# A change to a kernel

A Trainium2 kernel in raw Bass. Each change is traced through the code before it is run; then its result is given, and at the end why.

## The inputs

From the reference program:

~~~python
D_MODEL = 1024
BATCH = 1
SEQ = 2048
DEPTH = 1
D_MIX = D_MODEL
D_A = D_MIX // 4
D_B = D_MIX // 4
D_C = D_MIX // 2
A_HEADS = 4
A_HEAD_DIM = D_A // A_HEADS
SGU_CHUNK = 128
CONV_WIDTH = 31
C_HEADS = 4
C_HEAD_DIM = D_C // C_HEADS
HGRN_CHUNK = 64
LN_EPS = 1e-5
DEEPNORM_ALPHA = (2 * DEPTH) ** 0.25
DEEPNORM_BETA = (8 * DEPTH) ** -0.25
SPLIT_SIZES = (D_A, D_A, D_A, D_B, D_B, D_B, D_C, D_C, D_C, D_C)
D_IN = 3 * D_A + 3 * D_B + 4 * D_C
_first_inputs = first_inputs
_narrow_inputs = first_inputs
D_MIX_2 = D_MODEL
POOL_WINDOWS = (2, 4, 8, 16)
N_POOL_GROUPS = len(POOL_WINDOWS)
POOL_WIDTH = D_MIX_2 // 4
POOL_GROUP = POOL_WIDTH // N_POOL_GROUPS
DIFF_WIDTH = D_MIX_2 // 2
DIFF_HEAD_DIM = 64
DIFF_HEADS = DIFF_WIDTH // (2 * DIFF_HEAD_DIM)
SB_WIDTH = D_MIX_2 - POOL_WIDTH - DIFF_WIDTH
SB_HEAD_DIM = 64
SB_HEADS = SB_WIDTH // SB_HEAD_DIM
D_IN_2 = POOL_WIDTH + 3 * DIFF_WIDTH + 3 * SB_WIDTH
D_FF = -(-(8 * D_MODEL) // (3 * 256)) * 256
Q_BLOCK = 128
def setup_inputs(seed=0):
    out = dict(first_inputs(seed))
    for name, value in second_inputs(seed + 1).items():
        if name != "x":
            out[name + "_2"] = value
    return out
def setup_inputs(seed=0):
    import zlib
    import numpy as np
    out = dict(_drawn_inputs(seed))
    spreads = {}
    factors = {'lam_q2_2': 64.0, 'lam_k2_2': 64.0}
    for name, (base, spread) in spreads.items():
        noise = np.random.default_rng([zlib.crc32(name.encode()), seed]).standard_normal(out[name].shape)
        drawn = base * np.exp(spread * noise) if base else spread * noise
        out[name] = __import__('jax').numpy.asarray(drawn.astype(out[name].dtype))
    for name, factor in factors.items():
        out[name] = (out[name] * factor).astype(out[name].dtype)
    return out
~~~

## The kernel

This version passes the check below. Parts that the changes do not touch are left out, as marked.

~~~python
from contextlib import ExitStack
import concourse.bass as bass
import numpy as np
from concourse import mybir
F32 = mybir.dt.float32
F32R = mybir.dt.float32r
BF16 = mybir.dt.bfloat16
U8 = mybir.dt.uint8
ALU = mybir.AluOpType
ACT = mybir.ActivationFunctionType
AX = mybir.AxisListType
D = 1024
SUB = 512
NT = SUB // 128
KB = D // 128
DFF = 2816
NF = DFF // 128
# ... lines 18 to 25 left out
PV = {}
# ... lines 27 to 34 left out
T_A, T_B, T_C, T_E, T_F = 0, 28, 36, 56, 64
# ... lines 36 to 47 left out
class Queue:
# ... lines 49 to 51 left out
    def do(self, fn, ns):
        self.now += ns
        s = Step(self, fn, self.now)
        self.items.append(s)
        return s
# ... lines 57 to 63 left out
    def wait(self, *steps):
        for s in steps:
            if s is not None:
                s.wanted = True
                self.now = max(self.now, s.end + 60)
                self.items.append((s,))
# ... lines 70 to 75 left out
    def play(self, e):
        seen = {}
        for s in self.items:
            if isinstance(s, tuple):
                s = s[0]
                sem = s.slot.sem if s.slot is not None else s.queue.sem
                if seen.get(id(sem), 0) < s.value:
# ... lines 83 to 95 left out
    return ap.tensor.name.startswith("bank")
# ... lines 97 to 99 left out
class Weaver:
    def __init__(self, pe):
        self.pe, self.lanes, self.ev = pe, [], {}
        self.share, self.budget, self.last = 0.6, 0.0, 0.0
    def add(self, gen, light=False):
        self.lanes.append(Lane(gen, self.pe.now, light))
# ... lines 106 to 116 left out
    def ready(self):
# ... lines 118 to 156 left out
class Region:
    def __init__(self, halves):
        self.halves = halves
        self.ready, self.free = [()] * 4, [()] * 4
    def pair(self, j, part):
        return self.halves[j // 2][:, j % 2, part, :, :].rearrange("p a n -> p (a n)")
    def block(self, k, part):
        j = k // 2
        return self.halves[j // 2][:, j % 2, part, k % 2, :]
def build(nc, x_t, x_n, wts, pv, rows, sgu_wt, sgu_bb, masks, pool_w, out, n_sub, dump=None):
    T = n_sub * SUB
    ctx = ExitStack()
    with ctx:
        def sem(name):
            return ctx.enter_context(nc.semaphore(name))
        pe, act, dve, pool, sp = (Queue(sem(n)) for n in ("s_pe", "s_act", "s_dve", "s_pool", "s_sp"))
        W = Weaver(pe)
        ev = W.ev
# ... lines 175 to 179 left out
        def load(name, out_ap, in_ap):
            s = slot(name)
            sp.wait(s.last)
            return sp.dma(out_ap, in_ap, s)
        def sb(name, shape, dt=F32, stack=ctx):
            return stack.enter_context(nc.sbuf_tensor(name, shape, dt))
        NRAW, NSLOT = 3, 4
        NW = NRAW - 1
# ... lines 188 to 193 left out
        raw = [sb(f"raw{i}", [128, 1024]) for i in range(NRAW)]
# ... lines 195 to 199 left out
        ident = pvt[:, PV["ident"]]
        def place(*sets):
            size = [sum(-(-(int(np.prod(shape[1:])) * (1 if dt == U8 else 4)) // 32) * 32 for _, shape, dt in a)
                    for a in sets]
            got = {}
            largest = size.index(max(size))
            for a in sets[:largest] + sets[largest + 1:]:
                with ExitStack() as st:
                    for name, shape, dt in a:
                        got[name] = sb(name, shape, dt, st)
            for name, shape, dt in sets[largest]:
                got[name] = sb(name, shape, dt)
            return got
        def two(name, shape, dt=F32, n=2):
            return [(f"{name}{i}", shape, dt) for i in range(n)]
        m = place([("Ub", [128, 2, 16 + SUB], F32)], two("GS", [128, SUB]))
        Ub, GS = m["Ub"], [m["GS0"], m["GS1"]]
        m = place([("R", [128, NT, D], F32)],
                  two("QS", [128, SUB], F32, 4) + two("PT", [128, 16 + SUB]))
# ... lines 219 to 229 stand in the diff
                  + [x for n in ("Fb", "Kb", "Qb", "Gb", "Sb", "Tb") for x in two(n, [128, SUB])]
                  + [("Ib", [128, NT, SUB], F32), ("St", [128, 4, 128], F32)] + two("SS", [128, 3, 128])
                  + [("Hc", [128, 2, HALO + SUB], F32), ("acc", [128, 2, SUB], F32), ("sg", [128, SUB], F32),
                     ("BG", [128, 2, SUB], F32), ("Vb", [128, NT, 256], F32), ("UG", [128, 2, SUB], F32),
                     ("uu", [128, SUB], F32), ("uc", [128, NT, 256], F32),
                     ("gb", [128, 2, D], F32)] + two("XS", [128, D]),
                  two("KS", [128, 2048], F32R, 3) + [("DQ", [128, 4, SUB], F32R),
                   ("P0", [128, 2048], F32), ("P1", [128, 2056], F32), ("P2", [128, 2048], F32)] + two("TP", [128, SUB])
                  + two("OR", [128, NT, 128]) + [("PY", [128, SUB], F32), ("PY2", [128, 128], F32), ("DV", [128, 16, 128], F32),
                   ("gf", [128, D], F32)]
# ... lines 240 to 249 left out
        bank = [ctx.enter_context(nc.psum_tensor(f"bank{i}", [128, 512], F32)) for i in range(8)]
        def dram(name, shape, dt=F32):
            return nc.dram_tensor(name, shape, dt, kind="Internal").ap()
        Yd = dram("Yd", [n_sub, 4, 128, 2, SUB])
        X1d = dram("X1d", [T, D])
        Y2d = dram("Y2d", [n_sub, 4, 128, 2, SUB])
# ... lines 256 to 258 left out
        def mm(o, a, b, start, stop):
            n, w = width(b), width(a)
            ns = 0.42 * (max(n, 2 * w) if b.dtype == F32R else 4 * max(n, w) if b.dtype == F32 else n) + 2
            return pe.do(lambda e: e.matmul(o, a, b, start=start, stop=stop, skip_group_check=True), ns)
# ... lines 263 to 265 left out
        def actv(o, i, f, **kw):
            ns = 0.84 * width(i) + 190 + (91 if "accum_out" in kw else 0)
            if f not in (ACT.Copy, ACT.Square, ACT.Identity) and f != table["now"]:
                table["now"] = f
                ns += 1280
            return act.do(lambda e: e.activation(o, i, f, **kw), ns)
        def tt(o, a, b, op, q=None):
            q = q or dve
            return q.do(lambda e: e.tensor_tensor(o, a, b, op), 2.1 * width(o) + 60 if q is pool else 1.04 * width(o) + 70)
        def ts(o, a, s1, s2, op0, op1=None, **kw):
            ns = (1.04 if in_psum(a) or "accum_out" in kw else 0.8) * width(o) + 80
            if op1 is None:
                return dve.do(lambda e: e.tensor_scalar(o, a, s1, s2, op0, **kw), ns)
            return dve.do(lambda e: e.tensor_scalar(o, a, s1, s2, op0, op1, **kw), ns)
        def stt(o, a, s, b, op0, op1, **kw):
            return dve.do(lambda e: e.scalar_tensor_tensor(o, a, s, b, op0, op1, **kw), 1.04 * width(o) + 130)
        def pcol(name, j=0):
            return pvt[:, PV[name].start + j:PV[name].start + j + 1]
# ... lines 284 to 287 left out
        def cols(n):
            if small_at[0] + n > 256:
                small_at[0] = 0
            a = small_at[0]
            small_at[0] += n
            return small[:, a:a + n]
        def rstd(out_ap, var_ap, scale, eps_ap, after):
            act.wait(*after)
            a = actv(out_ap, var_ap, ACT.Sqrt, scale=scale, bias=eps_ap)
            dve.wait(a)
            return dve.do(lambda e: e.reciprocal(out_ap, out_ap), 6.3 * width(out_ap) + 70)
        raw_free = [None] * NRAW
        def fetch(i, src, stored=()):
            sp.wait(raw_free[i], *stored)
            return load(f"raw{i}", raw[i][:, :], src)
        def split(i, d, hi, lo, free=(), q=None):
            act.wait(d, *free)
            a = actv(hi, raw[i][:, :], ACT.Copy)
            q = q or pool
            q.wait(a, d, *free)
            b = tt(lo, raw[i][:, :], hi.bitcast(F32), ALU.subtract, q)
            raw_free[i] = b
            return a, b
        order = []
        for s in range(n_sub + 1):
            if s < n_sub:
                order += list(range(T_A, T_A + N_A - 6))
            if s > 0:
                order += list(range(T_B, T_B + N_B))
            if s < n_sub:
                order += list(range(T_A + N_A - 6, T_A + N_A))
            if s > 0:
                order += list(range(T_C, T_C + N_C))
        for s in range(n_sub):
            order += list(range(T_E, N_TILES))
        w_made, w_taken, w_loaded = [0], [0], []
        w_ready, w_used = {}, {}
        def make(upto):
            while w_made[0] < min(upto, len(order)):
                j = w_made[0]
                used = w_used.get(j - NSLOT)
                assert j < NSLOT or used is not None
                while len(w_loaded) < min(j + NW, len(order)):
                    n = len(w_loaded)
                    w_loaded.append(fetch(n % NW, wts[order[n]]))
                w_ready[j] = split(j % NW, w_loaded[j], whi[j % NSLOT][:, :], wlo[j % NSLOT][:, :], (used,),
                                   dve if j < NSLOT else pool)
                w_made[0] += 1
        def take(n, expect):
            j = w_taken[0]
            assert order[j] == expect, (order[j], expect)
            make(j + n)
            w_taken[0] += n
            for i in range(n):
                pe.wait(*w_ready[j + i])
            return list(range(j, j + n))
        for j in range(4):
            d = fetch(NW, x_t[0, j])
            if j == 0:
                for n in range(NW):
                    w_loaded.append(fetch(n, wts[order[n]]))
            Z[1].ready[j] = split(NW, d, Z[1].pair(j, 0), Z[1].pair(j, 1), q=dve)
            if j == 0:
                make(2)
        make(NSLOT)
        c_pv = load("c_pv", pvt[:, :], pv)
        c_rows = load("c_rows", gb[:, :, :], rows[:, 0:2 * D].rearrange("p (a n) -> p a n", a=2))
        c_sgug = load("c_sgug", sgug[:, :, :], rows[:, 3 * D:3 * D + 512].rearrange("p (a n) -> p a n", a=2))
        c_sguw = load("c_sguw", sguw[:, :, :], sgu_wt)
        c_sgub = load("c_sgub", sgub[:, :, :], sgu_bb)
        mask_in = Ib[:, :, :].rearrange("p a n -> p (a n)")[:, 0:7 * 128].rearrange("p (a n) -> p a n", a=7)
        a = load("c_mask", mask_in, masks)
        act.wait(a)
        c_mask = actv(lmask[:, :, :], mask_in, ACT.Copy)
        pool.do(lambda e: e.memset(eps_t[:, 0:1], LN_EPS), 200)
        pool.do(lambda e: e.memset(eps_t[:, 1:2], EPS), 200)
        pool.do(lambda e: e.memset(St[:, :, :], 0.0), 200)
# ... lines 365 to 367 left out
        ln_eps, rms_eps = eps_t[:, 0:1], eps_t[:, 1:2]
# ... lines 369 to 404 left out
        bank_free = {i: None for i in range(8)}
        gemm_banks = [0, 1]
        def next_bank():
            return bank_free[gemm_banks[n_bank[0] % len(gemm_banks)]]
        def gemm_bank():
            i = gemm_banks[n_bank[0] % len(gemm_banks)]
            n_bank[0] += 1
            pe.wait(bank_free[i])
            return i
        def fm(tile, z, o):
            j, = tile
            hi, lo = whi[j % NSLOT], wlo[j % NSLOT]
            for k in range(KB):
                c = slice(128 * k, 128 * k + 128)
                pe.wait(*z.ready[k // 2])
                mm(o, hi[:, c], z.block(k, 0), k == 0, False)
                mm(o, hi[:, c], z.block(k, 1), False, False)
                w_used[j] = mm(o, lo[:, c], z.block(k, 0), False, k == KB - 1)
                if k % 2:
# ... lines 424 to 450 stand in the diff
            yield [next_bank()] + [x for r in z.ready for x in r]
            b = gemm_bank()
            yield from fm(tile, z, bank[b][:, :])
            bank_free[b] = evac(bank[b][:, :], w_used[tile[0]])
        def last_used():
            return w_used[w_taken[0] - 1]
        def split_into(z, j, src, stored=()):
            d = fetch(NW, src, stored)
            yield [d]
            z.ready[j] = split(NW, d, z.pair(j, 0), z.pair(j, 1), z.free[j])
        def split_x(s, z):
            for j in range(4):
                yield from split_into(z, j, x_t[s, j])
                yield [z.ready[j][1]]
        def to(dst, f, key, after=(), eng=None):
            def evac(b, m):
                act.wait(m, *after)
                a = actv(dst, b, f)
                ev[key] = a
                return a
            return evac
        def phase_a(s):
            z = Z[0 if s else 1]
            n = [T_A]
            def blk(evac):
                yield from fm_block(n[0], z, evac)
                n[0] += 1
            def pair(evac):
                yield from tm_pairs(n[0], z, evac)
                n[0] += 2
            if s > 0:
                yield ("o read", s - 1, 0)
                yield ("o read", s - 1, 1)
            for c in range(2):
                def evac(b, p, m, c=c):
                    act.wait(m, c_mask, ev.get(("o read", s - 1, 0)), ev.get(("o read", s - 1, 1)))
                    a = actv(Ib[:, 2 * p:2 * p + 2, 256 * c:256 * c + 256],
                             b[:, :].rearrange("p (a n) -> p a n", a=2), ACT.Copy)
                    ev["i", s, c, p] = a
                    return a
                yield from pair(evac)
            for hp in range(2):
                if hp == 1:
                    if s > 0:
                        yield from phase_b(s - 1)
                    yield ("y stored", s, 0)
                elif s > 0:
                    yield ("y stored", s - 1, 1)
                prev = ev.get(("y stored", s, 0) if hp else ("y stored", s - 1, 1))
                prev = prev or ()
# ... lines 501 to 512 left out
                for j in range(2):
                    yield from blk(to(sg[:, :], ACT.Sigmoid, ("glu", s, j),
                                      tuple(prev) + (ev.get(("h", s, 0)) if j else None,)))
                    def evac(b, m, j=j):
                        dve.wait(m, ev["glu", s, j], ev.get(("halo", s - 1)), c_zero)
                        a = tt(Hc[:, j, HALO:HALO + SUB], b, sg[:, :], ALU.mult)
                        ev["h", s, j] = a
                        return a
# ... lines 521 to 529 left out
                def evac(b, p, m):
                    act.wait(m, *prev)
                    a = actv(Vb[:, 2 * p:2 * p + 2, :], b[:, :].rearrange("p (a n) -> p a n", a=2),
                             ACT.Gelu_apprx_tanh)
                    ev["v", s, p] = a
                    return a
                yield from pair(evac)
                for j in range(2):
                    def evac(b, m, j=j):
                        act.wait(m, ev.get(("ug", s, 0)) if j else ev.get(("ug", s - 1, 1)))
                        a = actv(uu[:, :], b, ACT.Gelu_apprx_tanh)
                        dve.wait(a, ev["ag", s, j])
                        ev["ug", s, j] = tt(UG[:, j, :], UG[:, j, :], uu[:, :], ALU.mult)
                        return a
# ... lines 544 to 548 left out
        def hgrn(s, hp):
            S4 = [b[:, :].rearrange("p (c t) -> p c t", c=NT) for b in (bank[2], bank[3])]
            A = [bank[2], bank[3]]
            B = [bank[4], bank[5]]
            free = ev.get(("hgrn banks",), [None] * 4)
            id4 = bc(ident, NT)
            scored = [None, None]
            for j in range(2):
# ... lines 557 to 562 left out
                pe.wait(ev["k", j], ev["q", s, hp, j], free[j])
# ... lines 564 to 568 left out
            for L in (0,) + LEVELS:
                ready = [None, None]
                for j in range(2):
# ... lines 572 to 595 left out
                    if L < 64:
                        yield [ready[j], merged]
                        pe.wait(ready[j], merged)
# ... lines 599 to 604 left out
            for j in range(2):
                h = 2 * hp + j
                yield [ev["ops", j], free[j]]
                pe.wait(ev["ops", j], free[j])
# ... lines 609 to 613 left out
            for j in range(2):
                h = 2 * hp + j
                yield [ev["kT", j], ev["i", s, hp, 0], ev["i", s, hp, 1], free[2 + j]]
                pe.wait(ev["kT", j], ev["i", s, hp, 0], ev["i", s, hp, 1], free[2 + j])
# ... lines 618 to 623 left out
            for c in range(NT - 1):
                for j in range(2):
                    h = 2 * hp + j
                    t = slice(128 * c, 128 * c + 128)
                    src = St[:, h, :] if c == 0 else SS[j][:, c - 1, :]
                    dve.wait(ev["dS", j], ev.get(("St", h)) if c == 0 else states[j][-1])
                    states[j].append(stt(SS[j][:, c, :], src, tot[j][:, c:c + 1], B[j][:, t], ALU.mult, ALU.add))
            for j in range(2):
                h = 2 * hp + j
                yield [ev["S", j], ev["kT", j], ev.get(("St", h)), *states[j]]
                pe.wait(ev["S", j], ev["kT", j], ev.get(("St", h)), *states[j])
# ... lines 635 to 646 left out
            for j in range(2):
                ss = cols(4)
                act.wait(ev["o", j])
                for c in range(NT):
                    a = actv(Fb[j][:, 128 * c:128 * c + 128], A[j][:, 128 * c:128 * c + 128], ACT.Square,
                             accum_out=ss[:, c:c + 1])
# ... lines 653 to 660 left out
            stored = []
            for j in range(2):
                h = 2 * hp + j
                yield [ev["on", j], free[2 + j]]
                pe.wait(ev["on", j], free[2 + j])
# ... lines 666 to 678 left out
        def conv(s):
# ... lines 680 to 695 left out
            done = []
            cn = acc[:, :, :].rearrange("p a n -> p (a n)").rearrange("p (c n) -> p c n", c=NT)
            for p in range(2):
                yield [a, ev.get(("bank6",))]
                pe.wait(a, ev.get(("bank6",)))
# ... lines 701 to 704 left out
                act.wait(m, ev.get(("uc read",)))
# ... lines 706 to 708 left out
            for c in range(NT):
                dve.wait(done[c // 2])
# ... lines 711 to 720 left out
            stored = []
# ... lines 722 to 737 left out
        def sgu(s):
# ... lines 739 to 758 left out
            stored = []
            for j in range(2):
                yield [x, ev.get(("bank7",))]
                pe.wait(x if j == 0 else None, ev.get(("bank7",)), c_tril)
# ... lines 763 to 769 left out
                y = tt(uc2[:, :].rearrange("p (c t) -> p c t", c=NT), b3, bc(sgub[:, j, :], NT), ALU.add)
                ev["bank7",] = y
                dve.wait(y)
                x = y = tt(UG[:, j, :], UG[:, j, :], uc2[:, :], ALU.mult)
                sp.wait(y)
                stored.append(load(f"ya{j}", Yd[s, 0, :, j, :], UG[:, j, :]))
                ev["Y", s, j] = stored[-1]
# ... lines 777 to 783 stand in the diff
                yield (key, s, 2 * j + 1)
                yield from split_into(z, j, src[s, j].rearrange("p a n -> p (a n)"),
                                      (ev[key, s, 2 * j], ev[key, s, 2 * j + 1]))
                ev[key, "split", s, j] = True
                yield [z.ready[j][1]]
        def rows_of(x, s):
# ... lines 790 to 796 stand in the diff
                yield [next_bank()]
                b = gemm_bank()
                if k == 0:
                    pe.wait(*ready)
                for c in range(NT):
                    m = tr(bank[b][:, 128 * c:128 * c + 128], src[:, c, 128 * k:128 * k + 128])
                act.wait(m, *z.free[k // 2])
                a = actv(z.block(k, 0), bank[b][:, :], ACT.Copy, scale=pcol(gname, k))
                dve.wait(a)
                bank_free[b] = stt(z.block(k, 1), bank[b][:, :], pcol(gname, k), z.block(k, 0).bitcast(F32),
                                   ALU.mult, ALU.subtract)
                z.ready[k // 2] = (a, bank_free[b])
                yield
            ev["src read",] = m
        def phase_b(s):
# ... lines 812 to 818 stand in the diff
                dst = R[:, 2 * p:2 * p + 2, 256 * cg:256 * cg + 256]
                a = stt(dst, dst, ALPHA, b[:, :].rearrange("p (a n) -> p a n", a=2), ALU.mult, ALU.add)
                ev["r", s, p] = a
                if cg == 3:
                    W.add(post_norm(s, p), True)
                return a
            yield from out_proj(T_B, z, evac)
            z.free = [(last_used(),)] * 4
            ev["B done", s] = True
        def post_norm(s, p):
            st, mv, rs, nm, ss, r2 = cols(24), cols(4), cols(2), cols(2), cols(2), cols(2)
            for q in range(2):
                c = 2 * p + q
                dve.wait(ev["r", s, p])
                for h in range(2):
                    x = dve.do(lambda e, q=q, c=c, h=h: e.bn_stats(
                        st[:, 12 * q + 6 * h:12 * q + 6 * h + 6], R[:, c, 512 * h:512 * h + 512]), 600)
# ... lines 836 to 843 left out
            steps = []
            if p:
                yield ("hn", s, 0)
            for q in range(2):
# ... lines 848 to 853 left out
                dve.wait(x, slot(f"x1{q}").last, ev.get(("xs read", q)))
# ... lines 855 to 862 left out
            for q in range(2):
                c = 2 * p + q
                act.wait(x, *steps)
# ... lines 866 to 872 left out
        def phase_c(s):
            tsl = slice(SUB * s, SUB * s + SUB)
# ... lines 875 to 883 left out
            def kq(dst, e_, key):
                def evac(b, m):
                    i = 2 * (nqs[0] % 2)
                    nqs[0] += 1
                    hi, lo = QS[i], QS[i + 1]
                    act.wait(m, src_read, slot(f"qs{i}").last)
                    a = actv(hi[:, :].bitcast(F32R), b, ACT.Copy)
                    dve.wait(a, slot(f"qs{i + 1}").last)
                    x = tt(lo[:, :].bitcast(F32R), b, hi[:, :], ALU.subtract)
                    sp.wait(a)
                    u = load(f"qs{i}", dst(e_, 0), hi[:, :])
                    sp.wait(x)
                    v = load(f"qs{i + 1}", dst(e_, 1), lo[:, :])
                    ev[key, s, e_] = (u, v)
                    return x
                return evac
            def vv(e_, both):
                def evac(b, p, m):
                    i = nqs[0] % 2 * 2
                    nqs[0] += 1
                    st = QS[i]
                    act.wait(m, src_read, slot(f"qs{i}").last, slot(f"qv{i}").last)
                    a = actv(st[:, :], b[:, :], ACT.Copy)
                    sp.wait(a)
                    sv = st[:, :].rearrange("p (a n) -> p a n", a=2)
                    t = NT * s + 2 * p
                    u = load(f"qs{i}", Vd[e_, :, t:t + 2, :], sv[:, :, 0:128])
                    v = load(f"qv{i}", Vd[e_ + 1, :, t:t + 2, :], sv[:, :, 128:256])
                    for x in range(2):
                        ev[("V", s, e_ + x)] = ev.get(("V", s, e_ + x), ()) + (u, v)
                    return a
                return evac
            n = [T_C]
            for j in range(2):
                def evac(b, m, j=j):
                    act.wait(m, ev.get(("pool read", s - 1, j)), ev.get(("halo2", s - 1)), c_zero)
                    ev["u", s, j] = actv(Ub[:, j, 16:], b, ACT.Copy)
                    return ev["u", s, j]
# ... lines 922 to 942 left out
        def pooling(s):
            n = 16 + SUB
            for j in range(2):
                u, t0, t1 = Ub[:, j, :], PT[0], PT[1]
                dve.wait(ev["u", s, j], ev["src read",], ev.get(("pool mm",)), slot("y2p").last)
                steps = [(slice(0, 128), t0, u, 1)]
# ... lines 949 to 952 left out
                for r, dst, src, w in steps:
                    lo = 2 * w - 1
# ... lines 955 to 967 left out
                pe.wait(x, ev.get(("bank7",)), c_poolw)
# ... lines 969 to 977 left out
            ev["halo2", s] = pool.do(lambda e: e.tensor_copy(Ub[:, :, 0:16], Ub[:, :, SUB:SUB + 16]), 200)
# ... lines 979 to 1010 left out
        def scores(i, half, qt, n, which, ready, use):
# ... lines 1012 to 1014 left out
            for c, w in enumerate(ws):
# ... lines 1016 to 1018 left out
                pe.wait(*sc_free[b - 2], *(ready if c == 0 else ()))
# ... lines 1020 to 1027 left out
        def apply_v(src, base, n, v_ap, o_ap, ready, v_ready, after_group):
# ... lines 1029 to 1043 left out
            for gi, g in enumerate(groups):
# ... lines 1045 to 1047 left out
                pe.wait(*tp_free[x], *(ready if gi == 0 else ()))
# ... lines 1049 to 1074 left out
        def diff_front(P, pn, qt, n, k, qd, which, l0):
# ... lines 1076 to 1078 left out
            for r in range(2):
                got = []
                def use(o, at, w, c, m, r=r, got=got):
                    dve.wait(m, *live[names[r]])
                    y = ts(B[r][:, at:at + w], o, -SCALE, None, ALU.mult, ALU.min,
                           accum_out=mn[:, 4 * r + c:4 * r + c + 1])
# ... lines 1085 to 1126 left out
        def attention():
# ... lines 1128 to 1136 left out
            def get(i, what):
                if i < len(heads) and (i, what) not in kq_of and known(*heads[i], "KQ"):
                    kq_of[i, what] = (load_q(*heads[i], what[1]) if what[0] == "q" else load_k(*heads[i], what[1]))
# ... lines 1140 to 1192 left out
            def back():
                yield ("att",)
                for u, (s, e_, half, qt) in enumerate(units):
                    i = heads.index((s, e_))
                    if (half, qt) == (0, 0):
# ... lines 1198 to 1209 left out
                        ss, fac = cols(NT * 128 // w), cols(NT * 128 // w)
# ... lines 1211 to 1243 left out
        def phase_e(s):
            nonlocal c_gf
            if s == 0:
                sp.wait(*ev["norms done",])
                c_gf = load("c_gf", gf[:, :], rows[:, 2 * D:3 * D])
            for c in range(NT):
                if s > 0:
# ... lines 1251 to 1286 stand in the diff
                nonlocal t
                tiles = take(2, t)
                t += 2
                for k in range(2):
                    yield ("act", s, sl, k)
                yield list(ev["act", s, sl, 0] + ev["act", s, sl, 1])
                pe.wait(*ev["act", s, sl, 0], *ev["act", s, sl, 1])
                for c in range(NT):
                    for h in range(2):
                        yield [next_bank()]
                        b = gemm_bank()
                        o = bank[b][:, :]
# ... lines 1299 to 1307 stand in the diff
                        if sl == NF // 2 - 1:
                            ev["rd last", s, c, h] = True
# ... lines 1310 to 1315 stand in the diff
                    def ev_gate(b, m, i=i):
                        act.wait(m, ev.get(("gs read", i)), ev.get(("gs free", i)), *u_read)
                        ev["gs", i] = actv(GS[i][:, :], b, ACT.Silu)
                        return ev["gs", i]
                    def ev_up(b, m, i=i, k=k, sl=sl):
# ... lines 1321 to 1327 stand in the diff
                    yield from fm_block(t, z, ev_gate)
                    yield from fm_block(t + 1, z, ev_up)
                    t += 2
                if sl:
                    yield from down(sl - 1)
# ... lines 1333 to 1347 stand in the diff
            for i in range(2):
                yield ("af read", s, NF - 2 + i)
            stage = [(OS[0], 0, "os0"), (OS[1], 0, "os1"), (AF[0], 0, "af0"), (AF[1], 0, "af1")]
            free = {"af0": ev["af read", 0], "af1": ev["af read", 1]}
            if s == n_sub - 1:
                stage += [(P0, 0, "p0"), (P0, SUB, "p1"), (P2, 0, "p2"), (P2, SUB, "p3")]
            s4, s2, r2 = cols(2 * NT), cols(NT), cols(NT)
            for c in range(NT):
                got = []
                for h in range(2):
                    yield ("rd last", s, c, h)
                    act.wait(ev["rd", c, h], ev["gs read", h], ev.get(("gs free", h)))
                    a = actv(GS[h][:, :], R[:, c, SUB * h:SUB * h + SUB], ACT.Square,
                             accum_out=s4[:, 2 * c + h:2 * c + h + 1])
# ... lines 1362 to 1367 left out
                for h in range(2):
                    dst, at, name = stage[(2 * c + h) % len(stage)]
                    hs = slice(SUB * h, SUB * h + SUB)
                    dve.wait(x, c_gf, slot(name).last, free.get(name), *(live["P0"] + live["P2"] if name[0] == "p" else ()))
# ... lines 1372 to 1377 left out
        def program():
# ... lines 1379 to 1392 left out
            yield from phase_b(n_sub - 1)
            yield from phase_c(n_sub - 1)
            if dump in ("X1", "Y2"):
                return
            yield ("pool y", n_sub - 1)
            bank_free[7] = ev["bank7",]
            gemm_banks.append(7)
            for s in range(n_sub):
                if s == 0:
# ... lines 1402 to 1408 stand in the diff
                yield from phase_a(0)
            W.run(only())
            W.drain()
            sp.wait(*[ev["Y", s, e] for s in range(n_sub) for e in range(8)])
            for s in range(n_sub):
                sp.wait(slot("out").last)
                sp.dma(out[s], Yd[s], slot("out"))
        elif dump is None:
            W.run(program())
            W.drain()
        elif dump == "Y2":
            W.run(program())
            W.drain()
            sp.wait(*[ev["Y2", s, e] for s in range(n_sub) for e in range(8)])
# ... lines 1423 to 1425 left out
        elif dump == "X1":
            W.run(program())
            W.drain()
            sp.wait(*[ev["x1", s, e] for s in range(n_sub) for e in range(4)])
# ... lines 1430 to 1440 left out
def layout(i):
# ... lines 1442 to 1444 left out
    n_sub = x.shape[0] // SUB
    x_t = c(x.reshape(n_sub, SUB, 4, 2, 128).transpose(0, 2, 4, 3, 1)).reshape(n_sub, 4, 128, 1024)
    def fm(w, at):
        return w[:, at:at + 128].reshape(8, 128, 128).transpose(1, 0, 2).reshape(128, 1024)
    def tm(w, at):
        v = w[:, at:at + 256].reshape(2, 4, 128, 256).transpose(0, 2, 1, 3).reshape(2, 128, 1024)
        return [v[0], v[1]]
    w1, w2 = i["w_in"][0], i["w_in_2"][0]
    au, av, ag, bval, bglu, bg, cq, cf, ci, cg = (0, 256, 512, 768, 1024, 1280, 1536, 2048, 2560, 3072)
# ... lines 1454 to 1474 left out
    wts = c(np.stack(t))
# ... lines 1476 to 1511 left out
def kernel(**inputs):
# ... lines 1513 to 1519 left out
    for name, a in ins.items():
        arrays[f"in_{name}_dram"] = a
        args.append(nc.dram_tensor(f"in_{name}_dram", a.shape, _mybir.dt.from_np(a.dtype), kind="ExternalInput").ap())
# ... lines 1523 to 1527 left out
~~~

## The check

Each version is built for the chip and then run in the instruction-level simulator with its race detector on. The run must end, and the outputs must be finite and agree with the reference within bounds. A version can fail by a data race, a semaphore race, a deadlock, NaN or inf, wrong values, a read of memory that it has not written, or a refusal by the build. The simulator fills memory that was never written with NaN and refuses most reads of bytes that still belong to an earlier tile.

## Change 1, to the kernel above

~~~diff
--- before.py
+++ after.py
@@ -219,11 +219,8 @@
         R = m["R"]
         QS = [m[f"QS{i}"] for i in range(4)]
         PT = [m[f"PT{i}"] for i in range(2)]
-        m = place([("Z0b", [128, 2, 2, 2, SUB], F32R)],
-                  [("AH", [128, 2, 2, SUB], F32R), ("AL", [128, 2, 2, SUB], F32R)],
-                  [("HN", [128, NT, D], F32)])
-        AH, AL, HN = m["AH"], m["AL"], m["HN"]
-        Z = [Region([sb("Z0a", [128, 2, 2, 2, SUB], F32R), m["Z0b"]]),
+        A = sb("Z0b", [128, 2, 2, 2, SUB], F32R)
+        Z = [Region([sb("Z0a", [128, 2, 2, 2, SUB], F32R), A]),
              Region([sb("Z1a", [128, 2, 2, 2, SUB], F32R), sb("Z1b", [128, 2, 2, 2, SUB], F32R)])]
         m = place([("sguw", [128, 4, 128], F32), ("sgub", [128, 2, 128], F32), ("sgug", [128, 2, 256], F32),
                    ("lmask", [128, 7, 128], U8)]
@@ -424,27 +421,41 @@
                     yield
                     if k == 3:
                         make(j + NSLOT)
-        def tm(tiles, z, t, o):
+        def tm(tiles, z, t, o, halves=(0, 1)):
             tsl = slice(128 * t, 128 * t + 128)
-            for half, j in enumerate(tiles):
+            for half in halves:
+                j = tiles[half]
                 hi, lo = whi[j % NSLOT], wlo[j % NSLOT]
-                for q in range(4):
+                order = (2, 3, 0, 1) if half else (0, 1, 2, 3)
+                for q in order:
                     k = 4 * half + q
                     c = slice(256 * q, 256 * q + 256)
                     pe.wait(*z.ready[k // 2])
                     mm(o, z.block(k, 0)[:, tsl], hi[:, c], k == 0, False)
                     mm(o, z.block(k, 1)[:, tsl], hi[:, c], False, False)
-                    w_used[j] = mm(o, z.block(k, 0)[:, tsl], lo[:, c], False, k == KB - 1)
+                    w_used[j] = mm(o, z.block(k, 0)[:, tsl], lo[:, c], False, k == 5)
                 yield
                 if half == 0:
                     make(tiles[0] + NSLOT)
-        def tm_pairs(expect, z, evac):
+        def tm_pairs(expect, z, evac, halves_first=False):
             tiles = take(2, expect)
+            if halves_first:
+                banks = []
+                for p in range(2):
+                    yield [next_bank()]
+                    banks.append(gemm_bank())
+                    for q in range(2):
+                        yield from tm(tiles, z, 2 * p + q, bank[banks[p]][:, 256 * q:256 * q + 256], (0,))
+                yield [x for r in z.ready for x in r]
             for p in range(2):
-                yield [next_bank()]
-                b = gemm_bank()
+                if halves_first:
+                    b = banks[p]
+                else:
+                    yield [next_bank()]
+                    b = gemm_bank()
                 for q in range(2):
-                    yield from tm(tiles, z, 2 * p + q, bank[b][:, 256 * q:256 * q + 256])
+                    yield from tm(tiles, z, 2 * p + q, bank[b][:, 256 * q:256 * q + 256],
+                                  (1,) if halves_first else (0, 1))
                 bank_free[b] = evac(bank[b], p, w_used[tiles[1]])
         def fm_block(expect, z, evac):
             tile = take(1, expect)
@@ -777,7 +788,7 @@
                 stored += [y, m]
             ev["sgu y stored", s] = tuple(stored)
         def split_y(s, z, src, key, *after):
-            for j in range(4):
+            for j in (0, 1, 3, 2):
                 if after[j % len(after)] is not None:
                     yield after[j % len(after)]
                 yield (key, s, 2 * j)
@@ -790,7 +801,7 @@
             return x[SUB * s:SUB * s + SUB, :].rearrange("(c p) n -> p c n", p=128)
         def out_proj(tile, z, evac):
             for cg in range(4):
-                yield from tm_pairs(tile + 2 * cg, z, lambda b, p, m, cg=cg: evac(b, p, m, cg))
+                yield from tm_pairs(tile + 2 * cg, z, lambda b, p, m, cg=cg: evac(b, p, m, cg), cg == 0)
         def to_features(src, gname, ready, z):
             yield list(ready)
             for k in range(KB):
@@ -812,7 +823,7 @@
             sp.wait(*(ev.get(("R read",)) or ()))
             r_in = load("R", R[:, :, :], rows_of(x_n, s))
             z = Z[0 if s == n_sub - 1 else 1]
-            for j in range(4):
+            for j in (0, 1):
                 yield ("Y", "split", s, j)
             def evac(b, p, m, cg):
                 dve.wait(m, r_in)
@@ -1251,36 +1262,74 @@
                     yield ("R read", s - 1, c)
                 sp.wait(*(ev["R read", s - 1, c] if s > 0 else ev["R read",]), ev["x1", s, c])
                 ev["r in", c] = load(f"R{c}", R[:, c, :], X1d[SUB * s + 128 * c:SUB * s + 128 * c + 128, :])
-            for j in range(4):
+            for j in (0, 1):
                 yield ("Y2", "split", s, j)
+            parts, r2 = cols(3 * NT), cols(NT)
             def evac(b, p, m, cg):
                 dve.wait(m, ev["r in", 2 * p], ev["r in", 2 * p + 1])
                 dst = R[:, 2 * p:2 * p + 2, 256 * cg:256 * cg + 256]
                 a = tt(dst, dst, b[:, :].rearrange("p (a n) -> p a n", a=2), ALU.add)
                 ev["r2", p] = a
+                if cg:
+                    cs = slice(0, 512) if cg == 1 else slice(256 * cg, 256 * cg + 256)
+                    for c in (2 * p, 2 * p + 1):
+                        act.wait(a, ev["junk",])
+                        ev["junk",] = actv(GS[1][:, 0:cs.stop - cs.start], R[:, c, cs], ACT.Square,
+                                           accum_out=parts[:, 3 * c + cg - 1:3 * c + cg])
+                if cg == 3:
+                    W.add(norm2(s, p, parts, r2), True)
                 return a
+            if s > 0:
+                yield ("out", s - 1)
+            ev["junk",] = ev.get(("gs free", 1))
             yield from out_proj(T_E, Z[0], evac)
-            xl_read = last_used()
-            Z[0].free[0] = Z[0].free[1] = (xl_read,)
+            Z[0].free = [(last_used(),)] * 4
             ev["E done", s] = True
-            ss, r2 = cols(NT), cols(NT)
-            steps = []
-            for c in range(NT):
-                act.wait(ev["r2", c // 2], xl_read)
-                a = actv(HN[:, c, :], R[:, c, :], ACT.Square, accum_out=ss[:, c:c + 1])
-                steps.append(a)
-                if c % 2:
-                    x = rstd(r2[:, c - 1:c + 1], ss[:, c - 1:c + 1], 1.0 / D, rms_eps, (a,))
-                    act.wait(x)
-                    for q in (c - 1, c):
-                        a = actv(HN[:, q, :], R[:, q, :], ACT.Copy, scale=r2[:, q:q + 1])
-                        steps.append(a)
-            yield from to_features(HN, "norm2_g", steps, Z[1])
+            z = Z[1]
+            for p in range(2):
+                yield ("norm2", s, p)
+                ready = ev["norm2", s, p]
+                yield list(ready)
+                for j in range(4):
+                    yield [next_bank()]
+                    b = gemm_bank()
+                    pe.wait(*ready)
+                    for i in range(4):
+                        c = 2 * p + i % 2
+                        k = 2 * j + i // 2
+                        m = mm(bank[b][:, 128 * i:128 * i + 128], R[:, c, 128 * k:128 * k + 128],
+                               GS[0][:, 128 * c:128 * c + 128], True, True)
+                    tok = slice(256 * p, 256 * p + 256)
+                    act.wait(m, *z.free[j])
+                    for i in range(2):
+                        a = actv(z.block(2 * j + i, 0)[:, tok], bank[b][:, 256 * i:256 * i + 256], ACT.Copy,
+                                 scale=pcol("norm2_g", 2 * j + i))
+                    dve.wait(a)
+                    for i in range(2):
+                        x = stt(z.block(2 * j + i, 1)[:, tok], bank[b][:, 256 * i:256 * i + 256],
+                                pcol("norm2_g", 2 * j + i), z.block(2 * j + i, 0)[:, tok].bitcast(F32),
+                                ALU.mult, ALU.subtract)
+                    bank_free[b] = x
+                    z.ready[j] = (a, x) + (z.ready[j] if p else ())
+                    yield
+            ev["gs read", 0] = m
+        def norm2(s, p, parts, r2):
+            two_ = slice(2 * p, 2 * p + 2)
+            x = ev["junk",]
+            yield [x]
+            dve.wait(x)
+            x = dve.do(lambda e: e.tensor_reduce(r2[:, two_], parts.rearrange("p (c n) -> p c n", n=3)[:, two_, :],
+                                                 AX.X, ALU.add), 80)
+            x = rstd(r2[:, two_], r2[:, two_], 1.0 / D, rms_eps, (x,))
+            dve.wait(x, ev.get(("gs read", 0)), ev.get(("gs free", 0)), ev["halo2", n_sub - 1])
+            for c in (2 * p, 2 * p + 1):
+                x = ts(GS[0][:, 128 * c:128 * c + 128], ident, r2[:, c:c + 1], None, ALU.mult)
+            ev["norm2", s, p] = (x,)
         def phase_f(s):
             if s > 0:
                 yield ("out", s - 1)
             t, z = T_E + 8, Z[1]
-            hn_read = ev["src read",]
+            z_read = Z[0].free[2]
             down_read = {}
             u_read = (ev["halo2", n_sub - 1], ev["pool read", n_sub - 1, 1])
             def down(sl):
@@ -1299,9 +1348,9 @@
                         for k, j in enumerate(tiles):
                             hi, lo = whi[j % NSLOT], wlo[j % NSLOT]
                             cs, hs = slice(128 * c, 128 * c + 128), slice(512 * h, 512 * h + 512)
-                            mm(o, AH[:, sl % 2, k, cs], hi[:, hs], k == 0, False)
-                            mm(o, AL[:, sl % 2, k, cs], hi[:, hs], False, False)
-                            m = mm(o, AH[:, sl % 2, k, cs], lo[:, hs], False, k == 1)
+                            mm(o, A[:, sl % 2, 0, k, cs], hi[:, hs], k == 0, False)
+                            mm(o, A[:, sl % 2, 1, k, cs], hi[:, hs], False, False)
+                            m = mm(o, A[:, sl % 2, 0, k, cs], lo[:, hs], False, k == 1)
                             w_used[j] = m
                         dve.wait(m, ev["r2", c // 2], ev.get(("rd", c, h)))
                         bank_free[b] = ev["rd", c, h] = tt(R[:, c, hs], R[:, c, hs], o, ALU.add)
@@ -1310,6 +1359,9 @@
                         yield
                         make(tiles[0] + NSLOT)
                 down_read[sl] = m
+                if sl == NF // 2 - 2:
+                    Z[0].free[3] = (m,)
+                    ev["down", s] = True
             for sl in range(NF // 2):
                 for k in range(2):
                     i = (2 * sl + k) % 2
@@ -1321,7 +1373,7 @@
                         dve.wait(m, ev["gs", i], ev.get(("af read", i)), slot(f"af{i}").last)
                         x = tt(AF[i][:, :], b, GS[i][:, :], ALU.mult)
                         ev["gs read", i] = x
-                        W.add(split_act(s, sl, k, i, x, down_read.get(sl - 2), hn_read), True)
+                        W.add(split_act(s, sl, k, i, x, *(z_read if sl < 2 else (down_read[sl - 2],))), True)
                         return x
                     if sl or k:
                         yield ("af read", s, 2 * sl + k - 2) if 2 * sl + k >= 2 else None
@@ -1333,15 +1385,15 @@
             W.add(last_norm(s), True)
             Z[1].free = [(w_used[w_taken[0] - 3],)] * 4
             yield from down(NF // 2 - 1)
-            Z[0].free[2] = Z[0].free[3] = (last_used(),)
+            Z[0].free[2] = (last_used(),)
             ev["F done", s] = True
         def split_act(s, sl, k, i, x, *after):
             yield [x]
             act.wait(x, *after)
-            a = actv(AH[:, sl % 2, k, :], AF[i][:, :], ACT.Copy)
+            a = actv(A[:, sl % 2, 0, k, :], AF[i][:, :], ACT.Copy)
             yield [a]
             pool.wait(a, *after)
-            y = tt(AL[:, sl % 2, k, :], AF[i][:, :], AH[:, sl % 2, k, :].bitcast(F32), ALU.subtract, pool)
+            y = tt(A[:, sl % 2, 1, k, :], AF[i][:, :], A[:, sl % 2, 0, k, :].bitcast(F32), ALU.subtract, pool)
             ev["af read", i] = ev["af read", s, 2 * sl + k] = y
             ev["act", s, sl, k] = (a, y)
         def last_norm(s):
@@ -1402,7 +1454,7 @@
                     W.add(split_y(0, Z[0], Y2d, "Y2", ("B done", n_sub - 1)), True)
                 yield from phase_e(s)
                 if s + 1 < n_sub:
-                    W.add(split_y(s + 1, Z[0], Y2d, "Y2", ("E done", s), ("E done", s), ("F done", s), ("F done", s)), True)
+                    W.add(split_y(s + 1, Z[0], Y2d, "Y2", ("E done", s), ("E done", s), ("F done", s), ("down", s)), True)
                 yield from phase_f(s)
         if dump == "Y":
             def only():
~~~

### Trace

1. Hunks in diff order.
- Hunk 1 drops the overlaid sets AH/AL and HN. It names the second half of Z[0] `A`, shape [128,2,2,2,512] F32R.
- Hunk 2 gives `tm` a `halves` argument, walks half 1 in the order q = 2,3,0,1, and moves stop to k == 5. `tm_pairs` gains `halves_first`, which runs half 0 of all four token blocks into two gemm banks and then half 1.
- Hunk 3 makes `split_y` visit j = 0,1,3,2.
- Hunk 4 has `out_proj` pass `cg == 0` as `halves_first`.
- Hunk 5 makes `phase_b` hold only for splits 0 and 1.
- Hunk 6 does the same in `phase_e`, adds Square partial sums into `parts` with GS[1] as junk, adds a `norm2` lane, and forms the normalised transposes as R times a diagonal in GS[0]. `z_read` replaces `hn_read`.
- Hunks 7 to 10 move AH/AL accesses onto `A`, publish ("down", s), and rework `free` and the split events.

2. Space and shape of `A`. Z0b holds 2*2*2*512*4 = 16384 bytes per partition. AH plus AL was 2 * (2*2*512*4) = 16384, and HN was 4*1024*4 = 16384. One tensor now stands where three equal overlays stood, so nothing grows. `A[:, sl % 2, 0, k, :]` is 512 wide, as was `AH[:, sl % 2, k, :]`. The indices fit.

3. Does `A` as activation storage collide with Z[0] blocks? Slot sl % 2 = 0 is pair j = 2 and slot 1 is pair j = 3. For sl < 2 the writers take `*z_read`, which is `Z[0].free[2]`, the last matmul of `out_proj`; later slots take `down_read[sl - 2]`. NF // 2 is 11, so sl runs 0 to 10. The last use of slot 1 is sl = 9 = NF // 2 - 2, where `Z[0].free[3] = (m,)` is set, and the last use of slot 0 is sl = 10, where free[2] is set. The split of j = 3 is held on ("down", s) and j = 2 on ("F done", s). `after[j % len(after)]` picks entries 3 and 2 to match. Each slot's reuse is therefore closed by its own last reader.

4. Stop flag. In half 1, q = 2,3,0,1 gives k = 6,7,4,5, so k == 5 really is the last. Start stays at k == 0 in half 0. A full `tm` call with halves (0, 1) still makes one start, 24 matmuls and one stop, and groups with `cg` 1 to 3 stay sound: q = 0 ends before q = 1 starts.

5. Do the weight slots survive `halves_first`? `make(tiles[0] + NSLOT)` reaches index tiles[0] + 3, whose previous occupant is tiles[0] - 1, already used up. Repeated calls do nothing more. The held tiles are not overwritten.

6. Are two banks held at once without a stall? In phase B `gemm_banks` is [0, 1]; p = 0 takes one and p = 1 the other. Neither `gemm_bank()` revisits a bank before its evac, since the next call comes with cg = 1. With bank 7 appended there are three. No cycle appears in these lines.

7. Now the bank contents under `halves_first`, for p = 0 in bank 0. The output is `bank[banks[p]][:, 256 * q:256 * q + 256]`, so q = 0 has columns 0..255 and q = 1 has 256..511 of one [128,512] F32 tensor, exactly 2 KiB. The matmuls in issue order:
- q = 0, halves (0,): k = 0 issues `mm(o, ..., k == 0, False)` with start true; eleven more add. Columns 0..255 hold the sum over k = 0..3, bits set.
- q = 1, halves (0,): k = 0 again issues start true, into columns 256..511 of the same bank.
- q = 0, halves (1,): k = 6 issues start false into columns 0..255.

Does the second start touch the first group's columns? The Trainium skill, on the PSUM page, states that a first_mm matmul clears the written bits of the whole 2 KiB bank on the quadrants it writes, whichever columns it names, and leaves the data. Both outputs cover 128 partitions, so all four quadrants are cleared. At the third item the bits of columns 0..255 are clear, so the hi product of k = 6 overwrites instead of adding; the following eleven matmuls add to it. Columns 0..255 finish with only k = 4..7. For q = 1 nothing clears its bits between its two halves (the half 1 calls have no start), so it ends right.

8. Can anything rescue it? No memset or other seed appears, and the earlier sum is simply replaced. `skip_group_check=True` is passed on every matmul, so the group check does not speak. The matmuls are on one queue and write PSUM in issue order, so this holds on every schedule. p = 1 repeats it in the other bank. The evac for cg = 0 then adds tokens of c = 0 and c = 2, features 0..255, with half of the contraction missing. That happens in `phase_b` for every s and again in `phase_e`. The affected R feeds the norm and the outputs; the values stay finite.

9. Hunks 5 and 6: is a split of j = 2 or 3 always emitted before half 1 reads it? Only ("Y", "split", s, 0) and 1 are yielded; `yield [x for r in z.ready for x in r]` evaluates `z.ready` as it stands, perhaps with entries of the region's earlier contents. If the split lane has not run by then, `pe.wait(*z.ready[k // 2])` waits on old steps and the PE can read blocks that the split then writes, ordered by an older `z.free[j]`. Whether that occurs depends on the lane order in `Weaver`, left out. It stays a possible race.

10. The new norm path. `ev["junk",]` is seeded from ("gs free", 1) before `out_proj`, and each Square waits for the previous one. `norm2` reads it after the last Square of its p. GS[0] gets r2-scaled identities after "gs read" 0 and "halo2". The four matmuls per bank each have start and stop true and 128 columns; each completes alone, so the cleared bits do no harm there. R as stationary and GS[0] as moving are both F32 in SBUF, which is legal. `ready` follows the last diagonal on the in-order vector queue, and its wait covers R's final add, issued earlier there.

11. Weighing. The certain fault is the second start in a shared bank, which drops k = 0..3 from half of the cg = 0 columns in both output projections. A race through stale `z.ready` is possible and would be reported during the run, but rests on unseen scheduling. No refusal or cycle was found. The forecast is a run that ends with finite outputs far outside the bounds.

Verdict before the run: it gives wrong values (chance of passing: 4 in 100).

### Result

The version failed with a data race.

~~~text
RaceCondition: Single-core race (core 0)
WRITE(Z0b) without proper synchronization with prior op READ(Z0b) which is PE instruction #9146, but this WRITE is only synchronized with PE instructions through #9137.
Prior Instruction I-10406 :  PE Matmult out=[dt.float32@bank1_set:[[512, 128], [1, 256]]] in=[dt.float32r@wlo1_set:[[1024, 128], [1, 256]], dt.float32r@Z0b_set:[[4096, 128], [1, 128]]] start_tensor_calc=False stop_tensor_calc=False tile_size=(128, 128) tile_position=(0, 0) 
Current Instruction I-30143 : ACT Activation wait:S[d_raw2]>=576 out=[dt.float32r@Z0b_set:[[4096, 128], [1, 1024]]] in=[dt.float32@raw2_set:[[1024, 128], [1, 1024]], 0, 1, 0] func=ActivationFunctionType.Copy  update:S[s_act]++1
~~~

## Trying a fix

Step 9's race is real: PE #9146 (wlo1, bank1) reads Z0b in half 1; the ACT split from raw2 then writes it, ordered only through #9137. Half 1 needs holds on splits 3 and 2. Step 7's second start remains and needs clearing once per bank.

~~~diff
--- before.py
+++ after.py
@@ -422,5 +422,5 @@
                     if k == 3:
                         make(j + NSLOT)
-        def tm(tiles, z, t, o, halves=(0, 1)):
+        def tm(tiles, z, t, o, halves=(0, 1), fresh=True):
             tsl = slice(128 * t, 128 * t + 128)
             for half in halves:
@@ -432,5 +432,5 @@
                     c = slice(256 * q, 256 * q + 256)
                     pe.wait(*z.ready[k // 2])
-                    mm(o, z.block(k, 0)[:, tsl], hi[:, c], k == 0, False)
+                    mm(o, z.block(k, 0)[:, tsl], hi[:, c], k == 0 and fresh, False)
                     mm(o, z.block(k, 1)[:, tsl], hi[:, c], False, False)
                     w_used[j] = mm(o, z.block(k, 0)[:, tsl], lo[:, c], False, k == 5)
@@ -446,5 +446,7 @@
                     banks.append(gemm_bank())
                     for q in range(2):
-                        yield from tm(tiles, z, 2 * p + q, bank[banks[p]][:, 256 * q:256 * q + 256], (0,))
+                        yield from tm(tiles, z, 2 * p + q, bank[banks[p]][:, 256 * q:256 * q + 256], (0,), q == 0)
+                for key in halves_first:
+                    yield key
                 yield [x for r in z.ready for x in r]
             for p in range(2):
@@ -800,7 +802,8 @@
         def rows_of(x, s):
             return x[SUB * s:SUB * s + SUB, :].rearrange("(c p) n -> p c n", p=128)
-        def out_proj(tile, z, evac):
+        def out_proj(tile, z, evac, late):
             for cg in range(4):
-                yield from tm_pairs(tile + 2 * cg, z, lambda b, p, m, cg=cg: evac(b, p, m, cg), cg == 0)
+                yield from tm_pairs(tile + 2 * cg, z, lambda b, p, m, cg=cg: evac(b, p, m, cg),
+                                    () if cg else late)
         def to_features(src, gname, ready, z):
             yield list(ready)
@@ -834,5 +837,5 @@
                     W.add(post_norm(s, p), True)
                 return a
-            yield from out_proj(T_B, z, evac)
+            yield from out_proj(T_B, z, evac, [("Y", "split", s, j) for j in (3, 2)])
             z.free = [(last_used(),)] * 4
             ev["B done", s] = True
@@ -1265,10 +1268,13 @@
             for j in (0, 1):
                 yield ("Y2", "split", s, j)
-            parts, r2 = cols(3 * NT), cols(NT)
+            parts = r2 = None
             def evac(b, p, m, cg):
+                nonlocal parts, r2
                 dve.wait(m, ev["r in", 2 * p], ev["r in", 2 * p + 1])
                 dst = R[:, 2 * p:2 * p + 2, 256 * cg:256 * cg + 256]
                 a = tt(dst, dst, b[:, :].rearrange("p (a n) -> p a n", a=2), ALU.add)
                 ev["r2", p] = a
+                if (cg, p) == (1, 0):
+                    parts, r2 = cols(3 * NT), cols(NT)
                 if cg:
                     cs = slice(0, 512) if cg == 1 else slice(256 * cg, 256 * cg + 256)
@@ -1283,5 +1289,5 @@
                 yield ("out", s - 1)
             ev["junk",] = ev.get(("gs free", 1))
-            yield from out_proj(T_E, Z[0], evac)
+            yield from out_proj(T_E, Z[0], evac, [("Y2", "split", s, j) for j in (3, 2)])
             Z[0].free = [(last_used(),)] * 4
             ev["E done", s] = True
~~~

Both projections now hold half 1 until splits 3 and 2 are emitted, so its reads wait for those writes. Only q = 0 starts a bank; q = 1 finds cleared bits and overwrites. Two gemm banks stay held during the hold, and the printed side lanes use other banks. Taking `parts` and `r2` after the hold keeps the 256-column ring from wrapping over them. An unseen lane or the untested GS[1] reuse remains a risk, but passing is likelier than not. Chance of passing: 77 in 100.

The patched version passed the check.

The run confirms that the patched version passes; it was not run on a chip. The holds cure the race and still let half 0 be issued before the late splits; no run tested the start flag or the moved `parts` alone. "Only q = 0 starts a bank" holds only for `cg` 0: elsewhere `fresh` is True for q = 1 too. "keeps the 256-column ring from wrapping" is too strong: `cols` checks no reader. The banks of the attention lanes are chosen in left-out lines, so the try's bank argument rests on those in part.

## Why change 1 failed

The rule comes from the code: `pe.wait` orders only against steps already recorded. Without a key to hold on, `z.ready[2]` may still name the finished Y split, and the later Y2 split waits on `z.free[2]`, set when `phase_b` ended. Four yields in `phase_e` protected these lines before. A chip would be harmed too: PE would multiply stale Y data, or blocks being overwritten.

The trace in hindsight. Step 9 reached the right place but left it as a possible race that "depends on the lane order in `Weaver`". The printed code shows more: after the cut, no printed line requires splits 2 and 3 to be emitted before half 1, and a list of old steps in `z.ready` does not hold it back. The order `(0, 1, 3, 2)` marks pair 2 as the last arrival.

Step 11 ranked the wrong-values fault first because it is certain, but the race detector stopped the run before any output was compared, so its forecast of a run that ends was false. The second start of step 7 is still a real fault by the PSUM page's zero-region rule. Its effect alone was not run. The patched version does not have it: it passes `q == 0` as `fresh` into `k == 0 and fresh`.

Step 1 miscounts: the diff has eleven hunks, and the reworked split events, with ("down", s) passed to `split_y`, stand in hunk 11.

Step 10 closed R's last add by vector queue order. The better reason is a chain: the Square waits for the add, and `norm2` waits for the Square.

To carry over. When a change starts a consumer before all its inputs are split, check that each late input's writer is emitted before the consumer looks up its step; a lookup that still returns an old step does not order the consumer after the new write, and the writer's free list may miss the new reads.
